# A change to a kernel

A Trainium2 kernel in raw Bass. Each change is traced through the code before it is run; then its result is given, and at the end why.

## The inputs

From the reference program:

~~~python
D_MODEL = 1024
BATCH = 1
SEQ = 256
DEPTH = 1
HEAD_DIM = 64
NSA_HEADS = 8
NSA_GROUPS = 2
NSA_REP = NSA_HEADS // NSA_GROUPS
CMP_BLOCK = 32
CMP_STRIDE = 16
CMP_HIDDEN = 256
SEL_BLOCK = 64
SEL_TOPK = 16
NSA_WINDOW = 512
NSA_QBLOCK = 128
SWA_HEADS = 8
SWA_KV_HEADS = 2
SWA_REP = SWA_HEADS // SWA_KV_HEADS
SWA_WINDOW = 128
SWA_QBLOCK = 128
D_FF = 4 * D_MODEL
NUM_BUCKETS = 32
MAX_DISTANCE = 1024
N_BIAS_HEADS = NSA_HEADS + SWA_HEADS
RMS_EPS = 1e-6
NSA_Q_DIM = NSA_HEADS * HEAD_DIM
NSA_KV_DIM = NSA_GROUPS * HEAD_DIM
SWA_Q_DIM = SWA_HEADS * HEAD_DIM
SWA_KV_DIM = SWA_KV_HEADS * HEAD_DIM
IN_SIZES = (NSA_Q_DIM,) + (NSA_KV_DIM,) * 6 + (3 * NSA_HEADS, SWA_Q_DIM, SWA_KV_DIM, SWA_KV_DIM, D_MODEL, D_MODEL)
IN_DIM = int(sum(IN_SIZES))
IN_OFFSETS = tuple(int(o) for o in np.cumsum(IN_SIZES)[:-1])
DEPTH_2 = 2
N_A_LAYERS = DEPTH_2 // 2
N_B_LAYERS = DEPTH_2 - N_A_LAYERS
POOL_WINDOWS = (2, 4, 8, 16)
N_POOL_GROUPS = len(POOL_WINDOWS)
HEAD_DIM_2 = 128
def setup_inputs(seed=0):
    out = dict(first_inputs(seed))
    for name, value in second_inputs(seed + 1).items():
        if name != "x":
            out[name + "_2"] = value
    return out
def setup_inputs(seed=0):
    import zlib
    import numpy as np
    out = dict(_drawn_inputs(seed))
    spreads = {}
    factors = {'attn_sinks': 6.858, 'kv_norm_2': 4.908, 'k_norm_2': 8.0, 'q_norm_2': 8.0}
    for name, (base, spread) in spreads.items():
        noise = np.random.default_rng([zlib.crc32(name.encode()), seed]).standard_normal(out[name].shape)
        drawn = base * np.exp(spread * noise) if base else spread * noise
        out[name] = jnp.asarray(drawn.astype(out[name].dtype))
    for name, factor in factors.items():
        out[name] = (out[name] * factor).astype(out[name].dtype)
    return out
~~~

## The kernel

This version passes the check below. Parts that the changes do not touch are left out, as marked.

~~~python
from contextlib import ExitStack
import math
import numpy as np
import concourse.bass as bass
from concourse import mybir
F32 = mybir.dt.float32
F32R = mybir.dt.float32r
ALU = mybir.AluOpType
ACT = mybir.ActivationFunctionType
AX = mybir.AxisListType
P = 128
T = 256
D = 1024
KT = D // P
# ... lines 15 to 23 left out
NMOD = 20
MLP_N = FF // 512
FFN_N = FF2 // 256
# ... lines 27 to 29 left out
START = {}
N_SLOTS = 0
for _n, _w in STAGES:
    START[_n] = N_SLOTS
# ... lines 34 to 38 left out
FFN_ORDER = [("g", 0, 0), ("g", 0, 1)]
# ... lines 40 to 42 left out
FFN_AT = {key: at for at, key in enumerate(FFN_ORDER)}
# ... lines 44 to 47 left out
MLP_AT = {key: at for at, key in enumerate(MLP_ORDER)}
# ... lines 49 to 158 left out
def build(nc, A, cst_dram, onehot_dram, dmask_dram, band_dram, bias_dram, out):
    with ExitStack() as ctx:
        def sb(name, shape, dt=F32):
            return ctx.enter_context(nc.sbuf_tensor(name, shape, dt))
        def sem(name):
            return ctx.enter_context(nc.semaphore(name))
# ... lines 165 to 176 left out
        mix = sb("mix", [P, 2048])
# ... lines 178 to 181 left out
        mods = sb("mods", [P, NMOD, KT])
        scal = sb("scal", [P, 8, KT])
# ... lines 184 to 194 left out
        bank = [ctx.enter_context(nc.psum_tensor(f"bank{i}", [P, 512], F32)) for i in range(8)]
        def const(name):
            return cst[:, CST[name][0]:CST[name][1]]
        ident, ones = const("ident"), const("ones")
        SA = {"ffn0": 0, "ffn1": 2, "kv": 3, "ffn2": 4, "moba": 5, "ffn3": 6}
        def cols(buf, a, *dims):
            n = int(np.prod(dims))
            v = buf[:, a:a + n]
            if len(dims) == 2:
                return v.rearrange("p (a b) -> p a b", a=dims[0])
            if len(dims) == 3:
                return v.rearrange("p (a b c) -> p a b c", a=dims[0], b=dims[1])
            return v
        gates = cols(wide, 0, 2, 2048)
        qn = cols(arena, 0, 4, T)
        qs = cols(arena, 1024, 4, T)
        o_swa = qs
        kT = cols(arena, 2048, 3, T)
        vv = cols(arena, 2816, 3, 2, P)
        kvr = cols(arena, 3584, 2, T)
        kvx = cols(arena, 4096, 2, 2, T)
        vcs = arena[0:16, 5120:5248].rearrange("p (g d) -> p g d", g=2)
        w2 = cols(arena, 5248, 2, 2, HD)
        cmpE = cols(acc[:, 1, :], 0, 2, 8, 16)
        blk = cols(mix, 0, 2, 480)
        bparts = [hsplit[:, 0:996], hsplit[:, 996:1992]]
        hrow = cols(mix, 1024, 2, T)[0:30]
        vrows = cols(mix, 0, 4, P)
        onehot = mix[0:32, 512:896]
        dmask = mix[0:16, 896:1280]
        relb = mix[0:32, 1280:1296]
        bvec = mix[0:16, 1600:1984]
        bias_nsa = cols(acc[:, 2, :], 0, NH, T)
        bias_swa = [cols(arena, 3584, 6, T), cols(cst, CST["cos"][0], 2, T)]
        prob1 = [mix[:, 386 * i:386 * i + 386] for i in range(4)]
        prob1T = [mix[:, 1544:1928], turned1[:]]
        prob = [mix[:, 384 * i:384 * i + 384] for i in range(3)]
        probT = [mix[:, 1152 + 384 * i:1536 + 384 * i] for i in range(2)]
        pcT = full[0:NCMP, :, :]
        mix_t = cols(mix, 0, 2, D)
# ... lines 235 to 247 stand in the diff
        k2 = cols(wide, 0, KT, T)
        v2 = cols(wide, 2048, 2, D)
        q2 = cols(arena, 0, KT, T)
        k_t = cols(arena, 0, 2, D)
        q_t = cols(arena, 2048, 2, D)
        q_raw, q_junk = (cols(ada[:, i, :], 0, 2, D) for i in range(2))
        turned_t = full[:].rearrange("p k n -> p (k n)").rearrange("p (t c) -> p t c", t=2)
        gain_rows = cols(turned1, 0, 2, P)
# ... lines 256 to 268 left out
        f_ready = sem("f_ready")
# ... lines 270 to 273 left out
        lo_done = sem("lo_done")
        pe_done = sem("pe_done")
# ... lines 276 to 331 left out
        o_lo = sem("o_lo")
# ... lines 333 to 335 left out
        y_hi = sem("y_hi")
        y_lo = sem("y_lo")
        g_act = sem("g_act")
        h_full = sem("h_full")
# ... lines 340 to 345 stand in the diff
        v2_taken = sem("v2_taken")
        k_taken = sem("k_taken")
        k_rotated = sem("k_rotated")
        k_turned = sem("k_turned")
# ... lines 350 to 356 left out
        dve_own = sem("dve_own")
# ... lines 358 to 365 left out
        QUERY_SLOTS = {0: (0, 0), 1: (0, 1), 3: (1304, 0), 4: (1304, 1)}
# ... lines 367 to 402 left out
        GATE_PARTS = {}
# ... lines 404 to 410 left out
        PIECE0 = {"mlp": 0, "ffn0": 2 * MLP_N, "ffn1": 2 * MLP_N + FFN_N, "ffn2": 2 * MLP_N + 2 * FFN_N,
                  "ffn3": 2 * MLP_N + 3 * FFN_N}
        PIECE_SLOT = [START["mlp"] + MLP_AT["d", i, q] for i in range(MLP_N) for q in range(2)]
# ... lines 414 to 425 left out
        def wait_f(eng, v, t, c):
            if t == 1 and c == 1:
                eng.wait_ge(pe_done, F_END[v])
            else:
                eng.wait_ge(f_ready, 3 * (v - 1) + 2 * t + c + 1)
        @block.sync
        def _(sp):
            def slot(n, view, src):
                if before(n):
                    sp.wait_ge(lo_done, before(n))
# ... lines 436 to 454 left out
            sp.dma_start(ident, cst_dram[:, 0:P]).then_inc(cst_in, 16)
            for t in range(2):
                sp.dma_start(xt[:, t, :], A["x"][0, t * P:(t + 1) * P, :]).then_inc(x_in[t], 16)
            for n in range(8):
                if n in QUERY_SLOTS:
                    c0, q = QUERY_SLOTS[n]
# ... lines 461 to 468 left out
            for n in range(8):
                c0 = q2_ + 512 * (n // 2)
                slot(G + n, v4, w_in[:, 4 * (n % 2):4 * (n % 2) + 4, c0:c0 + 512])
            pair_jobs = list(PAIR_JOBS.values())
            def up(n):
                s = UP + n
                w = A["w_up_nsa" if n % 2 else "w_up_swa"][0].rearrange("(g t d) c -> g d t c", g=2, d=HD)
                c0 = 512 * (n // 2)
                sp.wait_ge(lo_done, before(s))
                sp.dma_start(v4(raw, s)[0:HD], w[0][:, :, c0:c0 + 512]).then_inc(loaded[ring(s)], 16)
                sp.dma_start(v4(raw, s)[HD:P], w[1][:, :, c0:c0 + 512]).then_inc(loaded[ring(s)], 16)
# ... lines 480 to 501 left out
            def ffn(name):
                layer, sub = ffn_layer[name]
                wi = A["ffn_w_in_2"][layer, sub].rearrange("(k p) (a f) -> p k a f", p=P, a=2)
                wo = A["ffn_w_out_2"][layer, sub].rearrange("(k p) c -> p k c", p=P)
                for at, (kind, i, q) in enumerate(FFN_ORDER):
# ... lines 507 to 510 left out
                    sp.wait_ge(lo_done, before(n))
# ... lines 512 to 520 left out
            for n in range(8):
                c0, h = 512 * (n // 2), n % 2
# ... lines 523 to 599 left out
        def _(pe):
# ... lines 601 to 622 left out
            def piece(n):
                if n in PIECES_AT:
                    pe.wait_ge(mods_done, PIECES_AT[n])
                    partition_sum(PIECES_AT[n])
            def window(v, part):
                for r in WINDOW.get((v, part), ()):
                    if v != 4 and r and r == WINDOW.get((v, 0), WINDOW[v, part])[0]:
                        pe.wait_ge(mods_done, r)
                    partition_sum(r)
            def window_taken(v):
                pe.wait_ge(mods_done, max(WINDOW[w][-1] for w in WINDOW if w[0] == v) + 1)
            def turn_u(e, t):
                for c in range(2):
                    pe.wait_ge(u0_ready, 4 * turned(e) + 2 * t + c + 1)
                    for k in range(4):
                        ins = nc.tensor.transpose(bank[2 * t + c][:, k * P:(k + 1) * P],
                                                  xs_of(e)[:, t, 512 * c + k * P:512 * c + (k + 1) * P], ident)
                    ins.then_inc(u_turned, 1)
            def keep_busy(count, o):
# ... lines 642 to 651 stand in the diff
                    keep_busy(8, bank[3])
                if e in (5, 7):
                    keep_busy(10 if e == 5 else 14, bank[3 if e == 7 else 6])
                for t in range(2):
                    for q in range(2):
                        pe.wait_ge(lo_done, n + q + 1)
                        pe.wait_ge(u_lo, 4 * e + 2 * t + q + 1)
                        for k in range(4):
                            ins = u_part(o[t][:], n + q, 4 * q + k, k, t, q == 0 and k == 0, q == 1 and k == 3)
                        if t == 1:
                            ins.then_inc(pe_done, 1)
                        if t == 0 and q == 0:
# ... lines 664 to 674 stand in the diff
                pe.wait_ge(h_full, 2 * (chunk + 1))
                if p:
                    pe.wait_ge(h_lo, p)
                for k in range(2):
                    for t in range(2):
# ... lines 680 to 685 stand in the diff
                    s = slice(k * T + t * P, k * T + (t + 1) * P)
                    m = slice(512 * c, 512 * c + 512)
                    ins = mm3(bank[2 * t + c][:], hh[:, s], hl[:, s], v2k(whi, n)[:, k, m], v2k(wlo, n)[:, k, m],
                              first and k == 0, last and k == 1)
                return ins
            def down_wait(n, p):
                pe.wait_ge(lo_done, n + 1)
                pe.wait_ge(h_lo, p + 1)
            def down_half(n, p, t, first):
                for c in range(2):
                    ins = down_part(n, p, t, c, first, False)
                return ins
            def down(n, p, first=False):
                down_wait(n, p)
                down_half(n, p, 0, first)
                down_half(n, p, 1, first).then_inc(pe_done, 1)
                piece(n)
            def down_last(n, p):
                down_wait(n, p)
                for t in range(2):
                    for c in range(2):
                        down_part(n, p, t, c, False, True).then_inc(pe_done if t and c else f_ready, 1)
                piece(n)
            pe.wait_ge(cst_in, 16)
            keep_busy(20, bank[6])
            pe.wait_ge(mix_pre_in, 16)
            nc.tensor.transpose(bank[7][:, 384:392], vrows[0:8, 0, :], ident[0:8, 0:8]).then_inc(mix_pre_t, 1)
            keep_busy(14, bank[6])
            for c in range(2):
                for t in range(2):
                    pe.wait_ge(u0_ready, 2 * c + t + 1)
                    for k in range(4):
                        ins = nc.tensor.transpose(bank[2 + 2 * c + t][:, k * P:(k + 1) * P],
                                                  wide_t[:, t, 512 * c + k * P:512 * c + (k + 1) * P], ident)
# ... lines 720 to 722 left out
            nc.tensor.transpose(bank[7][:, 384:384 + NVEC], vrows[0:NVEC, 0, :], ident[0:NVEC, 0:NVEC]).then_inc(vec_t, 1)
            keep_busy(12, bank[6])
            def wide8(n, o, u_at=None):
                pe.wait_ge(lo_done, n + 1)
# ... lines 727 to 732 left out
                ins.then_inc(pe_done, 1)
                piece(n)
            def q_half(n, q, banks):
                pe.wait_ge(lo_done, n + 1)
# ... lines 737 to 744 left out
                ins.then_inc(pe_done, 1)
            def first_half(q, banks):
                wh, wl = v4(whi, q), v4(wlo, q)
                pe.wait_ge(u_lo, 2 * q + 2)
                for k in range(4):
                    if k == 3:
                        pe.wait_ge(lo_done, q + 1)
# ... lines 752 to 758 left out
                ins.then_inc(pe_done, 1)
            def k_and_v(n):
                pe.wait_ge(lo_done, n + 1)
# ... lines 762 to 769 left out
                ins.then_inc(pe_done, 1)
# ... lines 771 to 777 left out
            nc.tensor.transpose(bank[6][:, 288:320], vrows[0:32, 3, :], ident[0:32, 0:32]).then_inc(late_t, 1)
# ... lines 779 to 787 left out
            for a in range(2):
                pe.wait_ge(blk_lo, a + 1)
                for ii in range(16):
                    n = START["cmp"] + 2 * a + ii // 8
                    if ii % 8 == 0:
                        pe.wait_ge(lo_done, n + 1)
# ... lines 794 to 796 left out
                    if ii % 8 == 7:
                        ins.then_inc(pe_done, 1)
# ... lines 799 to 844 left out
            def gate_part(i, place):
                if (i, place) not in GATE_PARTS:
                    return
                chunk, k = GATE_PARTS[i, place]
# ... lines 849 to 854 left out
                if k % 4 == 0:
                    pe.wait_ge(lo_done, n + 1)
                for t in range(2):
                    ins = u_part(bank[(0 if chunk == 2 else 2) + t][:], n, k, k % 4, t, k == 0, k == 7)
                if k % 4 == 3:
                    ins.then_inc(pe_done, 1)
# ... lines 861 to 952 left out
            for n in range(4):
                pe.wait_ge(lo_done, UP + n + 1)
                pe.wait_ge(o_lo, 2 if n == 0 else 4)
# ... lines 956 to 962 left out
                ins.then_inc(pe_done, 1)
                if n == 2:
                    turn_y(0)
            def out_part(n, k0, t, c, o, first, last):
                for k in range(2):
                    m = slice(512 * c, 512 * c + 512)
                    ins = mm3(o[2 * t + c][:], uhi[:, k0 + k, tokens(t)], ulo[:, k0 + k, tokens(t)],
                              v2k(whi, n)[:, k, m], v2k(wlo, n)[:, k, m], first and k == 0, last and k == 1)
                return ins
            for q in range(4):
                n = START["out"] + q
                pe.wait_ge(lo_done, n + 1)
                pe.wait_ge(y_lo, q + 1)
                for t in range(2):
                    if q == 0 and t == 1:
                        pe.wait_ge(y_taken, 3)
                    for c in range(2):
                        ins = out_part(n, 2 * q, t, c, bank[0:4], q == 0, q == 3)
                        if q == 3 and not (t and c):
                            ins.then_inc(f_ready, 1)
                ins.then_inc(pe_done, 1)
                if q == 0:
                    turn_y(1)
                piece(n)
            b = START["mlp"]
            first_chunk(b, 1, [hidden_bank("mlp", 0, t) for t in range(2)])
            for i in range(1, MLP_N):
# ... lines 990 to 992 left out
                if i > 1:
                    pe.wait_ge(h_full, 2 * i)
                u_slot(b + MLP_AT["g", i, 0], 0, o)
                turn_h(2 * i - 2, i - 1, hf5, 0)
                u_slot(b + MLP_AT["g", i, 1], 1, o)
                turn_h(2 * i - 1, i - 1, hf5, 256)
                down(b + MLP_AT["d", i - 1, 0], 2 * i - 2, first=i == 1)
                if i == MLP_N - 1:
                    turn_h(2 * i, i, hf5, 0)
                down(b + MLP_AT["d", i - 1, 1], 2 * i - 1)
            i = MLP_N - 1
            turn_h(2 * i + 1, i, hf5, 256)
            down(b + MLP_AT["d", i, 0], 2 * i)
            down_last(b + MLP_AT["d", i, 1], 2 * i + 1)
            def ffn(name, e):
                b, p0, c0 = START[name], PIECE0[name], CHUNK0[name]
                o = [hidden_bank(name, 0, t) for t in range(2)]
                if e is None:
                    pe.wait_ge(k_done, 2)
                    pe.wait_ge(u2_lo, 1)
                    u_slot(b, 0, o)
                    pe.wait_ge(u2_lo, 2)
                    u_slot(b + 1, 1, o)
                else:
                    first_chunk(b, e, o)
                for i in range(1, FFN_N):
                    o = [hidden_bank(name, i, t) for t in range(2)]
                    if i > 1 or name == "ffn2":
                        pe.wait_ge(h_full, 2 * (c0 + i))
                    if i == 1 and e in (2, 4):
                        window_taken(e)
                    u_slot(b + FFN_AT["g", i, 0], 0, o)
# ... lines 1025 to 1043 stand in the diff
                for k in range(4):
                    kk = 4 * c + k
                    h = wide_t[:, t, kk * P:(kk + 1) * P]
                    ins = nc.tensor.matmul(bank[2 * t + c][:, k * P:(k + 1) * P], h,
# ... lines 1048 to 1055 left out
            def pooled(t):
                for c in range(2):
# ... lines 1058 to 1063 left out
                    ins.then_inc(pe_done if t and c else f_ready, 1)
            n = START["pool"]
            pe.wait_ge(pool_in, 32)
            keep_busy(16, bank[7])
            windows(0, 0)
            windows(0, 1)
            window(3, 0)
            pe.wait_ge(lo_done, n + 1)
# ... lines 1072 to 1075 left out
            window(3, 1)
            pooled(1)
            ffn("ffn1", 4)
# ... lines 1079 to 1088 left out
            u_slot(b + 3, 1, bank[6:8])
            pe.wait_ge(u2_full, 4)
            u_slot(b + 4, 0, bank[0:2])
# ... lines 1092 to 1094 left out
            u_slot(b + 5, 1, bank[0:2])
            u_slot(b + 6, 0, bank[2:4])
# ... lines 1097 to 1099 left out
            u_slot(b + 7, 1, bank[2:4])
            ffn("ffn2", None)
            def q_slot(n, o):
                pe.wait_ge(lo_done, n + 1)
# ... lines 1104 to 1107 left out
                ins.then_inc(pe_done, 1)
                piece(n)
# ... lines 1110 to 1123 left out
                pe.wait_ge(q_done, u // 2 + 1)
                return q2[:, u, :]
            pe.wait_ge(mods_done, len(PIECES))
            attention(8, NU, rotated, lambda u: k2[:, u, :],
# ... lines 1128 to 1143 stand in the diff
            own = [0]
            def link(ins):
                own[0] += 1
                ins.then_inc(act_own, 1)
                act.wait_ge(act_own, own[0])
            def conv(n):
                if n >= N_SLOTS:
                    return
                act.wait_ge(loaded[ring(n)], filled(n))
                if before(n):
                    act.wait_ge(pe_done, before(n))
                if n in QUERY_SLOTS:
                    for g in range(2):
                        ins = nc.scalar.activation(paired(whi, n, g), grouped(raw, n, g), ACT.Copy)
                else:
                    ins = nc.scalar.activation(whi[:, ring(n), :], raw[:, ring(n), :], ACT.Copy)
                ins.then_inc(hi_done, 1)
            def conv_tiles(n):
                act.wait_ge(loaded[ring(n)], filled(n))
                for k in range(4):
                    nc.scalar.activation(paired_tile(whi, n, k), grouped_tile(raw, n, k),
                                         ACT.Copy).then_inc(hi_done if k == 3 else tile_hi, 1)
# ... lines 1166 to 1176 left out
            def norm(v, t, parts=(0, 1)):
                for c in parts:
# ... lines 1179 to 1181 left out
                if 1 not in parts:
                    return
                link(root(t, 0))
                for c in range(2):
                    nc.scalar.activation(half_of(xs_of(v), t, c), half_of(xt, t, c), ACT.Copy,
# ... lines 1187 to 1193 left out
            def u_high(e, t):
                for c in range(2):
                    act.wait_ge(u_full, 4 * turned(e) + 2 * t + c + 1)
                    s = slice(4 * c, 4 * c + 4)
# ... lines 1198 to 1207 stand in the diff
                if silu:
                    nc.scalar.preload_act_table_set(SILU)
                u_high(v, 1)
                conv(n + 2)
# ... lines 1212 to 1220 left out
            def first_high(c):
                for t in range(2):
                    act.wait_ge(u_full, 2 * c + t + 1)
                    s = slice(4 * c, 4 * c + 4)
                    nc.scalar.activation(uhi[:, s, t * P:(t + 1) * P], full[:, s, t * P:(t + 1) * P],
                                         ACT.Copy).then_inc(u_hi, 1)
# ... lines 1227 to 1233 left out
            def entries_hi(a):
                act.wait_ge(blk_full, a + 1)
                nc.scalar.activation(bparts[a][:, 0:480], blk[:, a, :], ACT.Copy).then_inc(blk_hi, 1)
            def take_in(n):
                o = bank[n % 6]
                if n in (0, 1):
                    ins = nc.scalar.activation(qn[:, 2 * n:2 * n + 2, :], o[:], ACT.Copy, scale=HD ** -0.5)
                elif n in (3, 4):
                    ins = nc.scalar.activation(qs[:, 2 * n - 6:2 * n - 4, :], o[:], ACT.Copy, scale=HD ** -0.5)
                elif n == 2:
                    ins = nc.scalar.activation(kvr, o[:], ACT.Copy)
                else:
                    nc.scalar.activation(kT[:, n - 5, :], o[:, 0:T], ACT.Copy)
                    ins = nc.scalar.activation(vv[:, n - 5, :, :], o[:, T:2 * T], ACT.Copy)
                ins.then_inc(in_taken, 1)
            for n in range(8):
                act.wait_ge(pe_done, n + 1)
# ... lines 1251 to 1261 left out
            def take_gates(chunk):
                act.wait_ge(pe_done, G + 2 * chunk + 2)
# ... lines 1264 to 1268 left out
            for a in range(2):
                act.wait_ge(pe_done, START["cmp"] + 2 * a + 2)
# ... lines 1271 to 1274 left out
            nc.scalar.activation(h1[:].rearrange("p a m c -> p (a m) c")[:, :, 0:30],
                                 bank[6][:, 0:P].rearrange("p (a c) -> p a c", a=4)[:, :, 0:30], ACT.Copy).then_inc(h1_done, 1)
            act.wait_ge(ckv_mm, 1)
            nc.scalar.activation(kcT[:, 0:NCMP], bank[4][:, 256:256 + NCMP], ACT.Copy)
            nc.scalar.activation(vcs[0:NCMP, :, :], bank[5][0:NCMP, 256:256 + 2 * HD], ACT.Copy).then_inc(ckv_done, 1)
# ... lines 1280 to 1286 left out
            for q in range(4):
                nc.scalar.activation(pcT[:, 2 * q:2 * q + 2, :], bank[[2, 3, 6, 7][q]][0:NCMP, :],
                                     ACT.Copy).then_inc(cs_done, 1)
            def o_high(dst, src):
                nc.scalar.activation(dst, src, ACT.Copy).then_inc(o_hi, 1)
# ... lines 1292 to 1303 left out
            def first_copies(i):
                for u in (2 * i, 2 * i + 1):
# ... lines 1306 to 1308 left out
                    nc.scalar.activation(prob1T[u % 2], bank[6 + u % 2][:, 0:384], ACT.Copy).then_inc(s_copied, 1)
            for i in range(NP + 2):
# ... lines 1311 to 1320 left out
                if i == 6:
                    act.wait_ge(s_pv, NH)
                    for q in range(2):
                        nc.scalar.activation(o_swa[:, 2 * q:2 * q + 2, :], bank[2 + q][:], ACT.Copy).then_inc(o_taken, 1)
# ... lines 1325 to 1328 left out
                if i in (11, 12):
                    q = i - 11
                    act.wait_ge(o_taken, 2)
                    act.wait_ge(pe_done, G + 7)
# ... lines 1333 to 1346 left out
            def y_high(c):
                for q in (2 * c, 2 * c + 1):
                    act.wait_ge(y_turned, q + 1)
                    nc.scalar.activation(uhi[:, 2 * q:2 * q + 2, :], bank[4 + q][:], ACT.Copy).then_inc(y_hi, 1)
            act.wait_ge(pe_done, UP + 3)
# ... lines 1352 to 1354 left out
            act.wait_ge(pe_done, UP + 4)
# ... lines 1356 to 1358 left out
            conv(b + 4)
            turn(1, b + 4, normed=True)
            def h_high(p):
                act.wait_ge(h_turned, p + 1)
# ... lines 1363 to 1368 stand in the diff
                    link(nc.scalar.activation(hf5[:, t, :], hidden_bank("mlp", i, t)[:], ACT.Relu))
                    nc.scalar.activation(hf5[:, t, :], hf5[:, t, :], ACT.Square).then_inc(h_full, 1)
            b = START["mlp"]
            for at, (kind, i, q) in enumerate(MLP_ORDER[:-2]):
                if kind == "g" and i > 0:
                    h_high(2 * i - 2 + q)
                if kind == "g" and q == 1:
                    take_hidden(i)
                if kind == "d" and i == MLP_N - 2:
                    h_high(2 * MLP_N - 2 + q)
# ... lines 1379 to 1382 left out
            turn(2, b + len(MLP_ORDER), normed=True, silu=True)
            def ffn(name):
                b, p0, c0 = START[name], PIECE0[name], CHUNK0[name]
                for at, (kind, i, q) in enumerate(FFN_ORDER[:-2]):
# ... lines 1387 to 1403 stand in the diff
                root(t, 0).then_inc(pool_root, 1)
            for t in range(2):
                for c in range(2):
                    act.wait_ge(u_turned, 12 + 2 * t + c + 1)
                    nc.scalar.activation(uhi[:, 4 * c:4 * c + 4, t * P:(t + 1) * P],
                                         bank[2 * t + c][:].rearrange("p (k n) -> p k n", k=4), ACT.Copy).then_inc(u_hi, 1)
# ... lines 1410 to 1412 left out
            norm(4, 1, parts=(0,))
            u_high(4, 0)
            norm(4, 1, parts=(1,))
# ... lines 1416 to 1418 left out
            ffn("ffn1")
            b = START["kv"]
            turn(5, b)
            def k_part(c, t):
# ... lines 1423 to 1430 left out
                for h in range(4):
                    s = slice(h * P, (h + 1) * P)
                    ins = nc.scalar.activation(dst[:, s], src[:, s], ACT.Copy, scale=k_root_of[:, t, 4 * c + h:4 * c + h + 1])
                ins.then_inc(k_taken, 1)
            def heads_copy(p, dst, src, turned, done):
                act.wait_ge(turned, p + 1)
                nc.scalar.activation(dst[:, 2 * p:2 * p + 2, :], src[:], ACT.Copy).then_inc(done, 1)
            def q_roots(h0, count, parts):
                for t, src in parts:
                    nc.scalar.activation(q_raw[:, t, h0 * P:(h0 + count) * P], src, ACT.Copy).then_inc(q_taken, 1)
# ... lines 1441 to 1449 left out
                nc.scalar.activation(q, q, ACT.Copy, scale=-P ** -0.5).then_inc(q_root, 1)
            def take_v(c):
                for t in range(2):
                    nc.scalar.activation(v2[:, t, 512 * c:512 * c + 512], bank[2 * c + t][:], ACT.Copy).then_inc(v2_taken, 1)
            def u2_high(c):
                s = slice(4 * c, 4 * c + 4)
                nc.scalar.activation(uhi[:, s, :], full2[:, s, :], ACT.Copy).then_inc(u2_hi, 1)
            conv(b + 3)
            act.wait_ge(pe_done, b + 2)
# ... lines 1459 to 1462 left out
            act.wait_ge(pe_done, b + 4)
# ... lines 1464 to 1469 left out
            act.wait_ge(pe_done, b + 6)
            take_v(0)
            conv(b + 8)
            act.wait_ge(pe_done, b + 7)
# ... lines 1474 to 1486 left out
            act.wait_ge(pe_done, b + 2)
# ... lines 1488 to 1492 left out
            act.wait_ge(pe_done, b + 3)
# ... lines 1494 to 1497 left out
            def attention(count, base, between):
                for u in range(count + 2):
# ... lines 1500 to 1509 left out
                    if 0 <= v < count:
# ... lines 1511 to 1514 left out
                        nc.scalar.activation(probT[w % 2], bank[6 + w % 2][:, 0:384], ACT.Copy).then_inc(s_copied, 1)
# ... lines 1516 to 1533 left out
        def _(dve):
# ... lines 1535 to 1551 left out
            def conv(n):
                if n >= N_SLOTS:
                    return
                dve.wait_ge(hi_done, n + 1)
                if n in QUERY_SLOTS:
                    for g in range(2):
                        ins = nc.vector.tensor_tensor(paired(wlo, n, g), grouped(raw, n, g),
                                                      paired(whi, n, g).bitcast(F32), ALU.subtract)
                else:
                    ins = nc.vector.tensor_tensor(wlo[:, ring(n), :], raw[:, ring(n), :],
                                                  whi[:, ring(n), :].bitcast(F32), ALU.subtract)
                ins.then_inc(lo_done, 1)
                for j in JOBS_AT.get(n, ()):
                    job(j)
# ... lines 1566 to 1572 left out
            def take_sums(pieces):
# ... lines 1574 to 1585 left out
                for r in pieces:
# ... lines 1587 to 1591 left out
                    if m in GAIN_OF:
                        name, g = GAIN_OF[m]
                        link(nc.vector.scalar_tensor_tensor(out=scal[:, SA[name], :], in0=mods[:, m, :], scalar=1.0,
# ... lines 1595 to 1598 left out
            def take_window(v, parts=(0, 1)):
                take_sums([r for part in parts for r in WINDOW.get((v, part), ())])
            def add_x(v, t, c):
                s = slice(512 * c, 512 * c + 512)
                w = F_WEIGHT[v] if v in F_WEIGHT else st[:, t, 7:8]
                wait_f(dve, v, t, c)
                link(nc.vector.scalar_tensor_tensor(out=mix_t[:, t, s], in0=f_bank(v, t, c)[:], scalar=w,
                                                    in1=crow[F_ROW[v]][:, s], op0=ALU.mult, op1=ALU.mult))
                nc.vector.tensor_tensor(xt[:, t, s], xt[:, t, s], mix_t[:, t, s], ALU.add).then_inc(x_ready, 1)
            def affine(dst, t, c, g, shift, done):
                if shift is None:
# ... lines 1610 to 1614 left out
                for k in range(4):
                    kk = 4 * c + k
                    ins = nc.vector.tensor_scalar(dst[:, kk, t * P:(t + 1) * P], bank[2 * t + c][:, k * P:(k + 1) * P],
                                                  g[:, kk:kk + 1], shift[:, kk:kk + 1], ALU.mult, ALU.add)
                ins.then_inc(done, 1)
            def make_full(e, t, g, shift):
# ... lines 1621 to 1628 stand in the diff
                                            uhi[:, s, t * P:(t + 1) * P].bitcast(F32), ALU.subtract).then_inc(u_lo, 1)
            def add_all(v):
                for t in range(2):
                    if v not in F_WEIGHT:
# ... lines 1633 to 1648 stand in the diff
            dve.wait_ge(mix_pre_t, 1)
            nc.vector.tensor_copy(vec[:, 0:8], bank[7][:, 384:392]).then_inc(mix_pre_done, 1)
            dve.wait_ge(mix_pre_done, 1)
            dve.wait_ge(root0, 1)
# ... lines 1653 to 1664 left out
            def first_low(c):
                for t in range(2):
                    dve.wait_ge(u_hi, 2 * c + t + 1)
                    s = slice(4 * c, 4 * c + 4)
                    nc.vector.tensor_tensor(ulo[:, s, t * P:(t + 1) * P], full[:, s, t * P:(t + 1) * P],
                                            uhi[:, s, t * P:(t + 1) * P].bitcast(F32), ALU.subtract).then_inc(u_lo, 1)
            def conv_tile(n, k):
# ... lines 1672 to 1675 left out
                nc.vector.tensor_tensor(paired_tile(wlo, n, k), grouped_tile(raw, n, k), paired_tile(whi, n, k).bitcast(F32),
                                        ALU.subtract).then_inc(lo_done if k == 3 else tile_lo, 1)
# ... lines 1678 to 1708 left out
            def entries_lo(a):
                dve.wait_ge(blk_hi, a + 1)
                nc.vector.tensor_tensor(bparts[a][:, 480:960], blk[:, a, :], bparts[a][:, 0:480].bitcast(F32), ALU.subtract).then_inc(blk_lo, 1)
# ... lines 1712 to 1731 left out
            nc.vector.tensor_tensor(E, E, over_blocks(S[0]), ALU.subtract).then_inc(cs_dve, 1)
# ... lines 1733 to 1743 left out
            def o_low(q, o):
                s = slice(2 * q, 2 * q + 2)
                nc.vector.tensor_tensor(ulo[:, s, :], o, uhi[:, s, :].bitcast(F32), ALU.subtract).then_inc(o_lo, 1)
# ... lines 1747 to 1798 left out
            def gated(n, c0, banks):
                dve.wait_ge(pe_done, UP + n + 1)
# ... lines 1801 to 1808 left out
            def y_low(c):
                for q in (2 * c, 2 * c + 1):
                    dve.wait_ge(y_hi, q + 1)
                    s = slice(2 * q, 2 * q + 2)
                    nc.vector.tensor_tensor(ulo[:, s, :], bank[4 + q][:].rearrange("p (a b) -> p a b", a=2),
                                            uhi[:, s, :].bitcast(F32), ALU.subtract).then_inc(y_lo, 1)
# ... lines 1815 to 1836 left out
            turn(1, b, vec[:, vrow("mlp_pre")], None)
            take_window(1)
            conv(b + 2)
            def h_low(p):
                dve.wait_ge(h_hi, p + 1)
                nc.vector.tensor_tensor(hb(p)[1], bank[6][:], hb(p)[0].bitcast(F32), ALU.subtract).then_inc(h_lo, 1)
            for at, (kind, i, q) in enumerate(MLP_ORDER[:-2]):
                if kind == "g" and i > 0:
                    h_low(2 * i - 2 + q)
                if kind == "d" and i == MLP_N - 2:
                    h_low(2 * MLP_N - 2 + q)
                conv(b + at + 3)
                take_piece(b + at)
            b = START["ffn0"]
            dve.wait_ge(row_in["mlp_post"], 16)
            turn(2, b, scal[:, SA["ffn0"], :], mods[:, 0, :])
            take_window(2)
# ... lines 1854 to 1858 left out
            def ffn(name):
                b, p0, c0 = START[name], PIECE0[name], CHUNK0[name]
                g0 = 2 * (c0 - MLP_N)
                for at, (kind, i, q) in enumerate(FFN_ORDER[:-2]):
                    if (kind, q) == ("g", 0) and i > 0:
                        h_low(p0 + i - 1)
                    if (kind, q) == ("g", 1):
                        for t in range(2):
                            dve.wait_ge(g_act, g0 + 2 * i + t + 1)
# ... lines 1868 to 1874 stand in the diff
                        gains_on_angles(0 if name == "ffn1" else 1)
                    if name == "ffn0" and at == 6:
                        dve.wait_ge(row_in["pool_scale"], 16)
                        nc.vector.tensor_tensor(crow[1], crow[1], crow[2], ALU.mult).then_inc(c5_scaled, 1)
                        dve.wait_ge(c5_scaled, 1)
            ffn("ffn0")
            n = START["pool"]
            def pool_input(t):
                dve.wait_ge(pool_root, t + 1)
                for c in range(2):
                    s = slice(512 * c, 512 * c + 512)
                    link(nc.vector.scalar_tensor_tensor(out=wide_t[:, t, s], in0=xt[:, t, s], scalar=st[:, t, 3:4],
                                                        in1=crow[4][:, s], op0=ALU.mult, op1=ALU.mult))
                    nc.vector.tensor_tensor(wide_t[:, t, s], wide_t[:, t, s], crow[3][:, s], ALU.add).then_inc(pool_h, 1)
            def pool_low(t):
                for c in range(2):
                    dve.wait_ge(u_hi, 12 + 2 * t + c + 1)
                    s = slice(4 * c, 4 * c + 4)
                    nc.vector.tensor_tensor(ulo[:, s, t * P:(t + 1) * P], bank[2 * t + c][:].rearrange("p (k n) -> p k n", k=4),
                                            uhi[:, s, t * P:(t + 1) * P].bitcast(F32), ALU.subtract).then_inc(u_lo, 1)
            def add_half(v, t):
# ... lines 1896 to 1903 stand in the diff
            add_half(4, 0)
            pool_low(1)
            add_half(4, 1)
            make_full(4, 0, scal[:, SA["ffn1"], :], mods[:, 6, :])
            u_low(4, 0)
            conv(n + 2)
            make_full(4, 1, scal[:, SA["ffn1"], :], mods[:, 6, :])
            u_low(4, 1)
            take_window(3)
            take_window(4)
# ... lines 1914 to 1920 stand in the diff
                    affine(full2, t, c, scal[:, SA["ffn2"], :], mods[:, 9, :], u2_full)
            conv(b + 2)
            def rotate(dst, src, turned, cos, sin):
# ... lines 1924 to 1944 left out
            def u2_low(c):
                dve.wait_ge(u2_hi, c + 1)
                s = slice(4 * c, 4 * c + 4)
                nc.vector.tensor_tensor(ulo[:, s, :], full2[:, s, :], uhi[:, s, :].bitcast(F32),
                                        ALU.subtract).then_inc(u2_lo, 1)
# ... lines 1950 to 1959 left out
            u2_low(0)
            conv(b + 9)
            conv(b + 10)
# ... lines 1963 to 1969 stand in the diff
            for t in range(2):
                dve.wait_ge(q_taken, t + 1)
                rotate_four(t, 0, q_t, q_raw[:, t, 0:512]).then_inc(q_rotated, 1)
# ... lines 1973 to 2017 left out
            conv(b + 7)
            conv(b + 8)
            b = START["ffn3"]
# ... lines 2021 to 2027 stand in the diff
    nc = bacc.Bacc("TRN2", target_bir_lowering=False, num_devices=1)
    tables = dict(zip(("table_cst", "table_onehot", "table_mask", "table_band"), shape_constants()))
    arrays, aps = {}, {}
# ... lines 2031 to 2043 left out
~~~

## The check

Each version is built for the chip and then run in the instruction-level simulator with its race detector on. The run must end, and the outputs must be finite and agree with the reference within bounds. A version can fail by a data race, a semaphore race, a deadlock, NaN or inf, wrong values, a read of memory that it has not written, or a refusal by the build. The simulator fills memory that was never written with NaN and refuses most reads of bytes that still belong to an earlier tile.

## Change 1, to the kernel above

~~~diff
--- before.py
+++ after.py
@@ -235,13 +235,16 @@
         wide_t = cols(wide, 0, 2, D)
         def xs_of(e):
             return mix_t if e else wide_t
-        act_g = cols(mix, 0, 2, 256)
-        hf2 = cols(mix, 512, 2, 256)
+        act_g = cols(mix, 1024, 2, 256)
+        hf2 = cols(mix, 1536, 2, 256)
         hf5 = cols(mix, 0, 2, 512)
         full2 = cols(mix, 0, KT, T)
         crow = [acc[:, 2, 0:D], acc[:, 2, D:2 * D], arena[:, 4480:5504]]
         def hb(p):
             return hsplit[:, (p % 2) * 1024:(p % 2) * 1024 + 512], hsplit[:, (p % 2) * 1024 + 512:(p % 2) * 1024 + 1024]
+        def token_half(a, t):
+            return a.rearrange("p (k n) -> p k n", k=2)[:, :, t * P:(t + 1) * P]
+        FFNS = ("ffn0", "ffn1", "ffn2", "ffn3")
         crow += [arena[:, 0:D], arena[:, D:2 * D]]
         band = cols(arena, 2048, 4, 272)
         pool_g = arena[:, 3136:3136 + D]
@@ -340,6 +343,10 @@
         h_turned = sem("h_turned")
         h_hi = sem("h_hi")
         h_lo = sem("h_lo")
+        last_mm = sem("last_mm")
+        last_turned = sem("last_turned")
+        last_hi = sem("last_hi")
+        last_lo = sem("last_lo")
         pool_in = sem("pool_in")
         pool_root = sem("pool_root")
         pool_h = sem("pool_h")
@@ -642,10 +649,14 @@
                 for _ in range(count):
                     nc.tensor.transpose(o[:, 0:P], ident, ident)
             def first_chunk(n, e, o):
-                window(e, 0)
-                if e == 2:
-                    keep_busy(18, bank[5])
-                turn_u(e, 0)
+                if e in (5, 7):
+                    turn_u(e, 0)
+                    window(e, 0)
+                else:
+                    window(e, 0)
+                    if e == 2:
+                        keep_busy(18, bank[5])
+                    turn_u(e, 0)
                 window(e, 1)
                 if e == 4:
                     pe.wait_ge(x_ready, 16)
@@ -664,11 +675,13 @@
                             turn_u(e, 1)
                 piece(n)
                 piece(n + 1)
-            def u_slot(n, q, o):
+            def u_slot(n, q, o, last=False):
                 pe.wait_ge(lo_done, n + 1)
                 for t in range(2):
                     for k in range(4):
                         ins = u_part(o[t][:], n, 4 * q + k, k, t, q == 0 and k == 0, q == 1 and k == 3)
+                    if last and t == 0:
+                        ins.then_inc(last_mm, 1)
                 ins.then_inc(pe_done, 1)
                 piece(n)
             def turn_h(p, chunk, hf, c0):
@@ -680,6 +693,15 @@
                         ins = nc.tensor.transpose(bank[6][:, k * T + t * P:k * T + (t + 1) * P],
                                                   hf[:, t, c0 + k * P:c0 + (k + 1) * P], ident)
                 ins.then_inc(h_turned, 1)
+            def turn_last(name, p, chunk, t):
+                pe.wait_ge(h_full, 2 * chunk + t + 1)
+                pe.wait_ge(h_lo, p)
+                if t:
+                    pe.wait_ge(last_lo, FFNS.index(name) + 1)
+                for k in range(2):
+                    ins = nc.tensor.transpose(bank[6][:, k * T + t * P:k * T + (t + 1) * P],
+                                              hf2[:, t, k * P:(k + 1) * P], ident)
+                ins.then_inc(h_turned if t else last_turned, 1)
             def down_part(n, p, t, c, first, last):
                 hh, hl = hb(p)
                 for k in range(2):
@@ -1025,19 +1047,26 @@
                     if i == 1 and name == "ffn2":
                         pe.wait_ge(k_done, 4)
                     turn_h(p0 + i - 1, c0 + i - 1, hf2, 0)
-                    u_slot(b + FFN_AT["g", i, 1], 1, o)
+                    u_slot(b + FFN_AT["g", i, 1], 1, o, last=i == FFN_N - 1)
                     n = b + FFN_AT["d", i - 1, 0]
                     if i == 1 and name == "ffn2":
                         pe.wait_ge(v2_taken, 4)
                     if i < FFN_N - 1:
                         down(n, p0 + i - 1, first=i == 1)
                 i = FFN_N - 1
-                down_wait(n, p0 + i - 1)
-                down_half(n, p0 + i - 1, 0, False)
-                turn_h(p0 + i, c0 + i, hf2, 0)
-                down_half(n, p0 + i - 1, 1, False).then_inc(pe_done, 1)
-                piece(n)
-                down_last(b + FFN_AT["d", i, 0], p0 + i)
+                last, p = b + FFN_AT["d", i, 0], p0 + i
+                turn_last(name, p, c0 + i, 0)
+                down_wait(n, p - 1)
+                down_half(n, p - 1, 0, False)
+                pe.wait_ge(lo_done, last + 1)
+                pe.wait_ge(last_lo, FFNS.index(name) + 1)
+                for c in range(2):
+                    down_part(last, p, 0, c, False, True).then_inc(f_ready, 1)
+                turn_last(name, p, c0 + i, 1)
+                down_half(n, p - 1, 1, False).then_inc(pe_done, 1)
+                pe.wait_ge(h_lo, p + 1)
+                for c in range(2):
+                    down_part(last, p, 1, c, False, True).then_inc(pe_done if c else f_ready, 1)
             ffn("ffn0", 2)
             def windows(t, c):
                 pe.wait_ge(pool_h, 2 * t + c + 1)
@@ -1128,16 +1157,17 @@
                       lambda u, kt: v2[:, kt, u * P:(u + 1) * P],
                       lambda u: bank[u // 2][:, (u % 2) * T:(u % 2 + 1) * T],
                       lambda u: None, lambda u: True, lambda u: True, last_heads)
-            for q in range(4):
-                n = START["wo"] + q
-                pe.wait_ge(lo_done, n + 1)
-                pe.wait_ge(o_lo, 4 + q + 1)
-                for t in range(2):
-                    for c in range(2):
-                        ins = out_part(n, 2 * q, t, c, bank[4:8], q == 0, q == 3)
-                        if q == 3 and not (t and c):
-                            ins.then_inc(f_ready, 1)
-                ins.then_inc(pe_done, 1)
+            n = START["wo"]
+            for q, t in ((0, 0), (0, 1), (1, 0), (1, 1), (2, 0), (3, 0), (2, 1), (3, 1)):
+                if t == 0:
+                    pe.wait_ge(lo_done, n + q + 1)
+                    pe.wait_ge(o_lo, 4 + q + 1)
+                for c in range(2):
+                    ins = out_part(n + q, 2 * q, t, c, bank[4:8], q == 0, q == 3)
+                    if q == 3 and not (t and c):
+                        ins.then_inc(f_ready, 1)
+                if t:
+                    ins.then_inc(pe_done, 1)
             ffn("ffn3", 7)
         @block.scalar
         def _(act):
@@ -1198,10 +1228,12 @@
                     nc.scalar.activation(uhi[:, s, t * P:(t + 1) * P], full[:, s, t * P:(t + 1) * P],
                                          ACT.Copy).then_inc(u_hi, 1)
             def turn(v, n, normed=False, silu=False):
-                conv(n + 1)
                 if normed:
+                    conv(n + 1)
                     post(v)
                 norm(v, 0)
+                if not normed:
+                    conv(n + 1)
                 norm(v, 1, parts=(0,))
                 u_high(v, 0)
                 norm(v, 1, parts=(1,))
@@ -1363,6 +1395,15 @@
                 if p >= 2:
                     act.wait_ge(pe_done, PIECE_SLOT[p - 2] + 1)
                 nc.scalar.activation(hb(p)[0], bank[6][:], ACT.Copy).then_inc(h_hi, 1)
+            def last_high(name, t):
+                p = PIECE0[name] + FFN_N - 1
+                if t:
+                    act.wait_ge(h_turned, p + 1)
+                else:
+                    act.wait_ge(last_turned, FFNS.index(name) + 1)
+                    act.wait_ge(pe_done, PIECE_SLOT[p - 2] + 1)
+                nc.scalar.activation(token_half(hb(p)[0], t), token_half(bank[6][:], t),
+                                     ACT.Copy).then_inc(h_hi if t else last_hi, 1)
             def take_hidden(i):
                 act.wait_ge(pe_done, START["mlp"] + MLP_AT["g", i, 1] + 1)
                 for t in range(2):
@@ -1387,17 +1428,23 @@
                     if (kind, q) == ("g", 0) and i > 0:
                         h_high(p0 + i - 1)
                     if (kind, q) == ("g", 1):
-                        act.wait_ge(pe_done, b + at + 1)
                         for t in range(2):
+                            if t == 0 and i == FFN_N - 1:
+                                act.wait_ge(last_mm, FFNS.index(name) + 1)
+                            else:
+                                act.wait_ge(pe_done, b + at + 1)
                             nc.scalar.activation(act_g[:, t, :], hidden_bank(name, i, t)[:, 0:256],
                                                  ACT.Silu).then_inc(g_act, 1)
+                        if i == FFN_N - 1:
+                            last_high(name, 0)
                     conv(b + at + 3)
-                h_high(p0 + FFN_N - 1)
+                last_high(name, 1)
                 nc.scalar.preload_act_table_set(LN_EXP)
             ffn("ffn0")
             n = START["pool"]
-            conv(n + 1)
             for t in range(2):
+                if t:
+                    conv(n + 1)
                 for c in range(2):
                     act.wait_ge(x_ready, 8 + 2 * t + c + 1)
                     link(square(half_of(xt, t, c), half_of(mix_t, t, c), t, c))
@@ -1621,8 +1668,8 @@
                 for c in range(2):
                     dve.wait_ge(u_turned, 4 * e + 2 * t + c + 1)
                     affine(full, t, c, g, shift, u_full)
-            def u_low(e, t):
-                for c in range(2):
+            def u_low(e, t, parts=(0, 1)):
+                for c in parts:
                     dve.wait_ge(u_hi, 4 * e + 2 * t + c + 1)
                     s = slice(4 * c, 4 * c + 4)
                     nc.vector.tensor_tensor(ulo[:, s, t * P:(t + 1) * P], full[:, s, t * P:(t + 1) * P],
@@ -1633,16 +1680,34 @@
                         dve.wait_ge(f_root, 2 * (v - 1) + t + 1)
                     for c in range(2):
                         add_x(v, t, c)
-            def turn(v, n, g, shift):
+            def last_low(name, t):
+                p = PIECE0[name] + FFN_N - 1
+                if t:
+                    dve.wait_ge(h_hi, p + 1)
+                else:
+                    dve.wait_ge(last_hi, FFNS.index(name) + 1)
+                nc.vector.tensor_tensor(token_half(hb(p)[1], t), token_half(bank[6][:], t), token_half(hb(p)[0], t).bitcast(F32),
+                                        ALU.subtract).then_inc(h_lo if t else last_lo, 1)
+            def turn(v, n, g, shift, ending=None):
                 if v not in F_WEIGHT:
                     conv(n + 1)
-                add_all(v)
-                if v == 6:
-                    take_window(6, parts=(0,))
-                make_full(v, 0, g, shift)
-                u_low(v, 0)
                 if v in F_WEIGHT:
+                    add_x(v, 0, 0)
+                    add_x(v, 0, 1)
+                    if ending:
+                        last_low(ending, 1)
+                    add_x(v, 1, 0)
+                    if v == 6:
+                        take_window(6, parts=(0,))
+                    make_full(v, 0, g, shift)
+                    u_low(v, 0, parts=(0,))
+                    add_x(v, 1, 1)
+                    u_low(v, 0, parts=(1,))
                     conv(n + 1)
+                else:
+                    add_all(v)
+                    make_full(v, 0, g, shift)
+                    u_low(v, 0)
                 make_full(v, 1, g, shift)
                 u_low(v, 1)
             nc.vector.memset(eps[:], EPS).then_inc(eps_ready, 1)
@@ -1868,7 +1933,7 @@
                             nc.vector.tensor_tensor(hf2[:, t, :], act_g[:, t, :], hidden_bank(name, i, t)[:, 256:512],
                                                     ALU.mult).then_inc(h_full, 1)
                         if i == FFN_N - 1:
-                            h_low(p0 + i)
+                            last_low(name, 0)
                     conv(b + at + 3)
                     take_piece(b + at)
                     if (name, at) in (("ffn1", 8), ("ffn2", 12)):
@@ -1896,8 +1961,9 @@
                 for c in range(2):
                     add_x(v, t, c)
             add_half(3, 0)
+            last_low("ffn0", 1)
+            pool_input(0)
             conv(n + 1)
-            pool_input(0)
             add_half(3, 1)
             pool_low(0)
             pool_input(1)
@@ -1914,7 +1980,7 @@
             conv(n + 3)
             ffn("ffn1")
             b = START["kv"]
-            turn(5, b, scal[:, SA["kv"], :], mods[:, 18, :])
+            turn(5, b, scal[:, SA["kv"], :], mods[:, 18, :], "ffn1")
             take_window(5)
             for t in range(2):
                 for c in range(2):
@@ -1963,7 +2029,7 @@
             u2_low(1)
             ffn("ffn2")
             b = START["wq"]
-            turn(6, b, scal[:, SA["moba"], :], mods[:, 12, :])
+            turn(6, b, scal[:, SA["moba"], :], mods[:, 12, :], "ffn2")
             take_window(6, parts=(1,))
             conv(b + 2)
             conv(b + 3)
@@ -2021,7 +2087,11 @@
             turn(7, b, scal[:, SA["ffn3"], :], mods[:, 15, :])
             conv(b + 2)
             ffn("ffn3")
-            add_all(8)
+            for t in range(2):
+                add_x(8, t, 0)
+                add_x(8, t, 1)
+                if t == 0:
+                    last_low("ffn3", 1)
 def kernel(**inputs):
     import concourse.bacc as bacc
     from concourse.bass_utils import run_bass_kernel_spmd
~~~

### Trace

1. Hunks in order.
 - `act_g`, `hf2` move from mix columns 0:1024 to 1024:2048; `token_half` and `FFNS` are added.
 - Four semaphores: `last_mm`, `last_turned`, `last_hi`, `last_lo`.
 - `first_chunk`: for e 5 and 7, `turn_u(e, 0)` goes before `window(e, 0)`.
 - `u_slot(last=)` increments `last_mm` after token half 0; `turn_last` writes bank 6 by token half.
 - PE FFN tail: the last chunk is done by halves; the `piece` calls of the last two slots go.
 - wo loop order becomes (0,0),(0,1),(1,0),(1,1),(2,0),(3,0),(2,1),(3,1).
 - ACT: `conv(n+1)` follows `norm(v, 0)` in un-normed turns; `last_high`; the pool's conv moves after t=0.
 - DVE: `last_low`, `u_low(parts)`, a reordered `turn`, the pool order, and the final add loop.

2. Move inside mix. `mix_t[:,0]` is 0:1024 and `mix_t[:,1]` is 1024:2048, so act_g is `mix_t[:,1,0:512]` and hf2 is `mix_t[:,1,512:1024]`. Can `add_x(v,0,c)` or the pool's `square` of t=0 hit a live hf2? No, they write 0:1024. `add_x(v,1,c)` does hit both regions. PE's last read of hf2 is `turn_last(...,1)`, which increments `h_turned`; `last_high(1)` waits for it and raises `h_hi`; `last_low(1)` waits `h_hi`, and DVE issues it ahead of `add_x(v,1,0)` in turns 5 and 6, the pool and the final loop. Turn 7 follows wo, with no live hf2.

3. First write of the moved buffers in each FFN. In ffn0, 1 and 3, mix_t t=1 is read by `turn_u(e,1)`, which PE runs inside `first_chunk` before the pe_done of slot b+1 that ACT awaits before Silu. In ffn2, full2 fills all of mix; its readers are `u2_high` and `u2_low`, and slot b+1 waits `u2_lo` 2 first. Closed.

4. Semaphore counts at the tail, taking ffn0 (FFNS index 0), p = p0+FFN_N-1, chunk C = c0+FFN_N-1. `last_mm` becomes 1 after t=0 of g(N-1,1). ACT writes act_g[:,0]; DVE multiplies, h_full = 2C+1. `turn_last(0)` waits `h_full` 2C+1 and `h_lo` p, both met, and raises `last_turned` to 1; `last_high(0)` gives `last_hi` 1; `last_low(0)` gives `last_lo` 1. PE's t=1 half waits `h_full` 2C+2, `h_lo` p and `last_lo` 1, then raises `h_turned` to p+1, `h_hi` p+1, `h_lo` p+1. Each counter but `h_full`, which rises twice per chunk, rises once per p or once per FFN, so ffn3 gives 4 on the `last_*` ones. No wait can be met by another increment.

5. Does ACT reading the t=0 hidden bank collide with PE filling t=1? Each token half fills 512 columns (0:256 gate, 256:512 value), a full 2 KiB bank, so the two are separate banks. The collision rule in the Trainium skill's PSUM page is per bank and quadrant. The increment rides on the last matmul of t=0, and matmuls complete in program order (TensorE page), so the earlier `turn_h` read of hf2 is done before DVE overwrites it.

6. Bank 6. t=0 transposes write columns k*256+0:128; ACT reads, then DVE after `last_hi`. PE writes t=1 columns of the same bank only after `last_lo`, so both readers are finished. `token_half` takes (k=2, n=256) with t*128 columns, matching `k * T + t * P` in `turn_last` and the `s` slice of `down_part`. PSUM is read by ACT and DVE, one PSUM input per DVE op; legal.
 The next user, `keep_busy(10, bank[6])` for e=5, comes after PE's `wait_ge(h_lo, p + 1)`, so `last_low(1)` has read it.

7. hb(p) reuse. `last_high(0)` waits `PIECE_SLOT[p-2]+1` before overwriting the buffer; d(N-3) ends in the loop before. The t=1 half follows on ACT. PE reads hb(p) t=0 after `last_lo`, t=1 after `h_lo` p+1. Closed.

8. Accumulation and f_ready. Banks 0,1 take d(N-2) t=0, then d(N-1) t=0 with `first` False; then 2,3. f_ready rises t0c0, t0c1, t1c0 and pe_done ends it, as `wait_f` counts. pe_done still rises for d(N-2) before d(N-1). DVE reads banks 0,1 while PE writes 2,3.

9. Do the dropped `piece` calls lose a sum? DVE's `take_piece(b + at)` in the FFN runs over `FFN_ORDER[:-2]`, so it takes no sum at the two slots concerned. The PIECES_AT table is left out; the printed taker makes a piece there unlikely.

10. Cycles in `turn`. DVE: add 00, 01, `last_low(1)`, add 10, `make_full` t=0, u_low c=0, add 11, u_low c=1. ACT: `norm(v,0)` needs x_ready of t=0; conv(n+1) needs an older slot's pe_done; `norm(v,1,(0,))` needs add 10, already issued; `u_high(v,0)` needs make_full; `norm(v,1,(1,))` needs add 11. DVE's u_low c=0 needs only u_hi c=0. No cycle. PE's `last_lo` comes from DVE before its conv, and `h_lo` p+1 needs only adds 00 and 01, whose f_ready precedes `turn_last(1)`.
 Turn 6 takes window (6,0) early; e=6 keeps `window(e, 0)` first on PE, so it is fed.

11. Window move. For e=7, `pe.wait_ge(mods_done, len(PIECES))` stands before the last attention, so no piece can remain. For e=5, `take_window(5)` follows the turn on DVE and the window's `mods_done` wait asks only for earlier pieces, so no deadlock from it. The bank that `partition_sum` writes is left out, but `window(e, 1)` already ran after `turn_u(e, 0)`.

12. Turn 7 reads f from banks 4 to 7 and PE now starts the first chunk at u_lo 29, before `add_x(7,1,1)` has read bank 7. Can PE overwrite bank 7 first? Loop order is t then q: t=0,q=0 touches only `o[0]`; t=0,q=1 and all of t=1 wait u_lo 30, which follows add 11 on DVE. `turn_u(7,1)` writes banks 2,3. Hence only an `o[0]` equal to bank 7 would race; banks 4, 5 and 6 are already read before `make_full`. `hidden_bank` is left out, so this stays a small open risk.

13. wo loop. At (3,0) PE waits lo_done n+4 before slot n+2 is done; conv(n+3) needs the release of a slot at least as old as n+1 for any ring of two or more, and both slots 0 and 1 are done. f_ready rises twice at (3,0), once at (3,1,c=0); pe_done rises at t=1, in slot order. `first` is at q=0 for each t, in separate banks. u_high(7,0) writes t=0 tokens of uhi only after f_ready of t=1, when t=0 reads are done; u_high(7,1) follows pe_done. Closed.

14. Pool. ACT: squares t=0, root, conv(n+1), squares t=1. DVE: add_half(3,0), `last_low`, pool_input(0) waiting pool_root 1, conv(n+1). Same order on both, no cycle; PE's h_lo wait is fed before pool_input.

15. Every new wait is fed once and in order, and every moved buffer has its last reader ordered. The riskiest new access is `add_x(v,1,c)` over hf2, closed by `dve.wait_ge(h_hi, p + 1)` in `last_low`. The remaining doubts are unseen banks (step 12) and the pieces (step 9). A pass is forecast; if it fails, a PSUM race in turn 7 comes first.

Verdict before the run: it passes the check (chance of passing: 83 in 100).

### Result

The version passed the check. It also gave the right result on a Trainium2 chip.

## Why change 1 passed

A near version failed with a data race:

~~~text
RaceCondition: Single-core race (core 0)
WRITE(mix) without proper synchronization with prior op READ(mix) which is PE instruction #2989, but this WRITE is only synchronized with PE instructions through #2988.
Prior Instruction I-4140 :  PE Matmult wait:S[last_lo]>=1 out=[dt.float32@bank6_set+128:[[512, 128], [1, 128]]] in=[dt.float32@cst_set:[[1056, 128], [1, 128]], dt.float32@mix_set+768:[[2048, 128], [1, 128]]] start_tensor_calc=True stop_tensor_calc=True is_transpose=True tile_size=(128, 128) tile_position=(0, 0) 
[cut]
~~~

From that version to this one:

~~~diff
--- before.py
+++ after.py
@@ -236,6 +236,6 @@
         def xs_of(e):
             return mix_t if e else wide_t
-        act_g = cols(mix, 0, 2, 256)
-        hf2 = cols(mix, 512, 2, 256)
+        act_g = cols(mix, 1024, 2, 256)
+        hf2 = cols(mix, 1536, 2, 256)
         hf5 = cols(mix, 0, 2, 512)
         full2 = cols(mix, 0, KT, T)
~~~

The pass depends most on where `hf2` lies in `mix`. On the tail, `down_part(last, p, 0, c, False, True).then_inc(f_ready, 1)` frees DVE to run `add_x` for t=0, which writes `mix_t[:, 0]`, columns 0:1024, while PE has `turn_last(name, p, c0 + i, 1)` still to run. With `hf2 = cols(mix, 1536, 2, 256)` that transpose reads 1792:2048, out of reach.

The near version had `hf2 = cols(mix, 512, 2, 256)`. Its message names a PE transpose reading `mix` from column 768 (512 + 256) into bank 6 at 128, waiting `last_lo` at 1: the k=0 transpose of `turn_last` for t=1 in ffn0. The write was synchronized only through the instruction before it, as an increment on the last t=0 matmul would give. The write itself is cut; likely it is `add_x` for t=0, c=1, columns 512:1024.

The t=1 writes of `add_x`, which cover the new place, come after `last_low(..., 1)` on DVE, whose `dve.wait_ge(h_hi, p + 1)` follows `h_turned`.

The rule, that a write over bytes must be ordered after their last reader, is shown by the message; columns and order come from the code. The chip result is a pass; the near version on a chip: not run.

The trace in hindsight. Step 2 decided it: it asked whether the t=0 `add_x` can hit a live `hf2` and answered "No, they write 0:1024", the very overlap that broke the near version. Step 15 ranked the t=1 write higher; that one is closed by `h_hi` as stated.

Step 12 is false in "all of t=1 wait u_lo 30": 4·7+2+q+1 gives 31 and 32. They still come after 30, so its argument stands.

Step 9 (PIECES_AT), step 11 (the bank of `partition_sum`, the contents of WINDOW), and steps 5 and 12 (`hidden_bank`) rest on left-out lines. The pass shows no failure from the piece and bank 7 doubts under the check, without printing why.

To carry over. When a kernel's tail is split so that one token half's result is released before the other half's scratch has been read, compare the columns that the released consumer writes with the scratch still live. A later wait protects only the writes issued after it.
